# A change to a kernel

A Trainium2 kernel in raw Bass. Each change is traced through the code before it is run; then its result is given, and at the end why.

## The inputs

From the reference program:

~~~python
D_MODEL = 1024
BATCH = 1
SEQ = 256
DEPTH = 2
RET_HEADS = 4
RET_QK_DIM = 128
RET_V_DIM = 256
RET_CHUNK = 128
SB_HEADS = 8
SB_HEAD_DIM = 128
SB_BLOCK = 128
D_FF = 4 * D_MODEL
ROPE_BASE = 10000.0
NORM_EPS = 1e-6
GN_EPS = 1e-5
RET_QK = RET_HEADS * RET_QK_DIM
RET_V = RET_HEADS * RET_V_DIM
SB_W = SB_HEADS * SB_HEAD_DIM
IN_SIZES = (RET_QK, RET_QK, RET_V, RET_V, SB_W, SB_W, SB_W, D_MODEL, D_MODEL)
D_IN = RET_QK * 2 + RET_V * 2 + SB_W * 3 + D_MODEL * 2
DEPTH_2 = 1
D_MIX = D_MODEL
POOL_WINDOWS = (2, 4, 8, 16)
POOL_GROUPS = len(POOL_WINDOWS)
POOL_CH = 64
POOL_WIDTH = POOL_GROUPS * POOL_CH
MAX_WIN = max(POOL_WINDOWS)
HGRN_WIDTH = D_MIX - POOL_WIDTH
HGRN_HEAD_DIM = 128
HGRN_HEADS = HGRN_WIDTH // HGRN_HEAD_DIM
CHUNK = 64
D_FF_2 = 4 * D_MODEL
RMS_EPS = 1e-5
IN_WIDTH = POOL_WIDTH + 4 * HGRN_WIDTH
_drawn_inputs = setup_inputs
def setup_inputs(seed=0):
    out = dict(first_inputs(seed))
    for name, value in second_inputs(seed + 1).items():
        if name != "x":
            out[name + "_2"] = value
    return out
def setup_inputs(seed=0):
    import zlib
    import numpy as np
    out = dict(_drawn_inputs(seed))
    spreads = {}
    factors = {'hgrn_norm_g_2': 2.67}
    for name, (base, spread) in spreads.items():
        noise = np.random.default_rng([zlib.crc32(name.encode()), seed]).standard_normal(out[name].shape)
        drawn = base * np.exp(spread * noise) if base else spread * noise
        out[name] = __import__('jax').numpy.asarray(drawn.astype(out[name].dtype))
    for name, factor in factors.items():
        out[name] = (out[name] * factor).astype(out[name].dtype)
    return out
~~~

## The kernel

This version passes the check below. Parts that the changes do not touch are left out, as marked.

~~~python
import math
from contextlib import ExitStack
import numpy as np
import concourse.bass as bass
from concourse import mybir
F32 = mybir.dt.float32
F32R = mybir.dt.float32r
U32 = mybir.dt.uint32
U8 = mybir.dt.uint8
ALU = mybir.AluOpType
ACT = mybir.ActivationFunctionType
X_AXIS = mybir.AxisListType.X
P = 128
D = 1024
T = 256
TILES = T // P
KT = D // P
DEPTH = 2
HALF = 512
# ... lines 20 to 22 left out
CHUNK = 64
# ... lines 24 to 32 left out
NORM_EPS, RMS_EPS, GN_EPS = 1e-6, 1e-5, 1e-5
# ... lines 34 to 36 left out
LAYER_PIECES = MIX_PIECES + MLP_PIECES
FF_PAIRS = MLP_PIECES // 2
MIX_USES, MLP_USES, MIX2_USES = 36, FF_PAIRS, 13
LAYER_USES = MIX_USES + MLP_USES
ALL_PIECES = DEPTH * LAYER_PIECES + MIX2_PIECES - 1 + MLP_PIECES
ASIDE = "f1"
class Place:
    def __init__(self, fixed, *terms):
        self.fixed = fixed + sum(reg * stride for reg, stride in terms if isinstance(reg, int))
        self.terms = tuple(t for t in terms if not isinstance(t[0], int))
    def __add__(self, n):
        return Place(self.fixed + n, *self.terms)
    def slot(self, n):
        assert all(stride % n == 0 for _, stride in self.terms)
        return self.fixed % n
    def count(self, more=0, per=1):
        v = self.fixed // per + more
        for reg, stride in self.terms:
            v = reg * (stride // per) + v
        return v
def constants():
    f = np.float32
    half = P // 2
# ... lines 60 to 70 left out
    before = (s < t).astype(f)
# ... lines 72 to 76 left out
    for n, m in enumerate(LEVELS[:MASKED]):
        for t_back in range(TILES):
            first = np.arange(CHUNK // m) * 2 * m + t_back * m
# ... lines 80 to 85 left out
def build(nc, x, w_in, p_ret, p_sb, w_out, w_up, w_down, g_mix, g_mlp, g_final, norm_mix_g_2, w_in_2, pool_w_2,
# ... lines 87 to 89 left out
    with ctx:
# ... lines 91 to 103 left out
        HALVES = slice(0, PIECE // 2), slice(PIECE // 2, PIECE)
# ... lines 105 to 109 left out
        hT = place("hT", [P, KT, 2 * T], F32R)
        gain = place("gain", [P, 2, D], F32)
        htok_at = at[0]
        htok = place("htok", [P, TILES, D], F32)
# ... lines 114 to 117 left out
        sumsq = place("sumsq", [P, 4], F32)
# ... lines 119 to 122 left out
        row_bias = place("row_bias", [P, 2], F32)
# ... lines 124 to 132 left out
        ident, mean_w = (sq_c[:, i, :] for i in (0, 1))
# ... lines 134 to 205 left out
        LB_LOGIT, LB_EXP, LB, ONE_LESS, HNORM, PSCALE, LB_INV, LB_P = range(8)
        ps = ctx.enter_context(nc.psum_tensor("ps", [P, 8, HALF], F32))
        def sem(name):
            return ctx.enter_context(nc.semaphore(name))
# ... lines 210 to 215 left out
        consts_in, decay_in, masks_in = sem("consts_in"), sem("decay_in"), sem("masks_in")
        x_in = [sem("x_in0"), sem("x_in1")]
        ident_in, row_in, row_spread, first_half = (sem(n) for n in ("ident_in", "row_in", "row_spread", "first_half"))
        gain_in = [sem("gain_in0"), sem("gain_in1")]
        small_set = sem("small_set")
# ... lines 221 to 226 stand in the diff
        h_ready = sem("h_ready")
        h_hi, h_lo, row_sq, row_mean, row_ready = (sem(n) for n in ("h_hi", "h_lo", "row_sq", "row_mean", "row_ready"))
        h_turned = sem("h_turned")
        out_full = sem("out_full")
        down_full = sem("down_full")
# ... lines 232 to 271 left out
        def mixer_piece(k):
            return MIXER[k]
        def mixer_use(k):
            return sum(1 for name, i in MIXER[:k] if name not in ("sbv", "rv") or i % 2)
        def use_of(name, i, L):
            return Place(mixer_use(MIXER.index((name, i))), (L, LAYER_USES))
        BY_TILE = [(0, 0), (0, 1), (1, 0), (1, 1)]
        def token_bank(t, c):
            return 4 + 2 * t + c
        GATES = {"rg": 0, "ga": 4, "gb": 8, "psb": 12}
        GATE_OUT = [None] * 4 + [(0, i) for i in range(4)] + [(1, i) for i in range(4)]
        def gate_at(kind, i):
            return GATES[kind] + i
        def stages(k):
            todo = []
            for name, at_piece in (("sb_after", 9), ("sb_out", 11), ("sb_rest", 8), ("sb_logs", 7), ("sb_scores", 6)):
                for p in range(SB_H // 2):
# ... lines 289 to 351 left out
        def _(sp):
# ... lines 353 to 357 left out
            def gain_load(n, source, read=None):
                sp.wait_ge(*(read or (h_ready, n.count(1) * 4)))
# ... lines 360 to 436 left out
            first = DEPTH * LAYER_PIECES
# ... lines 438 to 450 left out
            gain_load(Place(7), final_norm_g_2, (h_ready, 8 + 4 * 5))
            ot = out.rearrange("b (n p) d -> (b n) p d", p=P)
            for t in range(TILES):
                for c in range(2):
                    half = slice(c * HALF, (c + 1) * HALF)
                    if (t, c) == BY_TILE[-1]:
                        sp.wait_ge(last_row, 1)
                    else:
                        sp.wait_ge(h_ready, 8 + 4 * 6 + 2 * t + c + 1)
                    sp.dma_start(ot[t][:, half], htok[:, t, half]).then_inc(out_sent, 16)
            sp.wait_ge(out_sent, 16 * 2 * TILES)
        @block.tensor
        def _(pe):
            def mm(o, lhsT, rhs, start, stop):
                return pe.matmul(o, lhsT, rhs, start=start, stop=stop)
# ... lines 466 to 469 left out
            def across(piece, use, moving):
# ... lines 471 to 473 left out
                for m in range(2):
                    for k in range(KT):
                        c = k * 256 + m * P
                        mm(ps[:, 2 * use.slot(2) + m, :], w_hi[:, s, c:c + P], moving[:, k, :], k == 0, False)
                pe.wait_ge(lo_ready, piece.count(1))
                for m in range(2):
                    for k in range(KT):
                        c = k * 256 + m * P
                        last = mm(ps[:, 2 * use.slot(2) + m, T:2 * T], w_lo[:, s, c:c + P], moving[:, k, 0:T], False,
                                  k == KT - 1)
                last.then_inc(piece_used, 1)
            def three(o, stationary, t, hi, lo, start, stop):
                a, b = stationary[:, t * P:(t + 1) * P], stationary[:, T + t * P:T + (t + 1) * P]
                mm(o, a, hi, start, False)
                mm(o, a, lo, False, False)
                return mm(o, b, hi, False, stop)
            def turn_tile(n, t, c):
                pe.wait_ge(h_ready, n.count(0) * 4 + (8 + 2 * t + c + 1))
                for k in range(4):
# ... lines 493 to 499 stand in the diff
                else:
                    pe.wait_ge(hi_ready, piece.count(1) * 2)
                    w = w_hi[:, piece.slot(SLOTS), :]
                if t == 0:
# ... lines 504 to 517 stand in the diff
                    w = aside_lo
                else:
                    pe.wait_ge(lo_ready, piece.count(1))
                    w = w_lo[:, piece.slot(SLOTS), :]
                for m in range(2):
                    bank = ps[:, 2 * use.slot(2) + m, T:2 * T]
# ... lines 524 to 530 stand in the diff
                between()
# ... lines 532 to 538 stand in the diff
                for k in range(2):
                    w = slice(k * D + c * HALF, k * D + (c + 1) * HALF)
                    last = three(ps[:, 4 + 2 * t + c, :], uT[:, slot, k, :], t, hi[:, w], lo[:, w],
                                 first and k == 0, last_one and k == 1)
                return last
            def down(piece, i, first, slot):
                pe.wait_ge(u_lo, i.count(1))
                for t, c in BY_TILE:
                    last = down_products(piece, slot, t, c, first, False)
                last.then_inc(piece_used, 1)
            def mlp(n, stage, piece, use, then=None):
                turn_tile(n, 1, 0)
                across_by_token(n, (piece, piece + 1), use, lambda: turn_tile(n, 1, 1), lambda: None)
                down(piece + 2, Place(0, *stage), True, 0)
                with pe.Fori(0, (FF_PAIRS - 4) // 2) as i:
                    here = Place(piece.fixed + 3, *piece.terms, (i, 4))
                    up = Place(use.fixed + 2, *use.terms, (i, 2))
                    for j in range(2):
                        across(here + 2 * j, up + j, hT)
                        down(here + (2 * j + 1), Place(1 + j, *stage, (i, 2)), False, (1 + j) % 2)
                across(piece + 27, use + 14, hT)
                across(piece + 28, use + 15, hT)
                for t in range(TILES):
                    for j, slot in enumerate((1, 0, 2)):
                        if t == 0:
                            pe.wait_ge(u_lo, Place(13 + j, *stage).count(1))
                        for c in range(2):
                            if then and (t, j, c) == (1, 2, 0):
                                turn_tile(then, 0, 0)
                                turn_tile(then, 0, 1)
# ... lines 569 to 580 left out
            def out_piece(piece, i, moving=hT):
# ... lines 582 to 596 left out
            for c in range(2):
                mm(ps[:, 2 + c, :], ones_row[0:1, :], gain_row[0:1, c * HALF:(c + 1) * HALF], True, True).then_inc(row_spread, 1)
# ... lines 599 to 602 left out
            for L in range(DEPTH):
# ... lines 604 to 608 left out
                def stage(name, i):
# ... lines 610 to 616 left out
                    elif name == "sb_after":
# ... lines 618 to 621 left out
                        for j in range(2):
                            bank = ps[:, 6 + j, :]
# ... lines 624 to 654 left out
                    elif name == "ret_var":
# ... lines 656 to 660 left out
                        mm(ps[:, 7, 0:T], mean_r, var_lo[:, :], False, True).then_inc(ret_var, 1)
                for k in range(MIX_PIECES):
# ... lines 663 to 665 left out
                    if kind in ("sbv", "rv"):
# ... lines 667 to 674 left out
                        def first_tile(j, between=None):
                            s, o = (piece + j).slot(SLOTS), ps[:, 2 * use.slot(2), :]
                            pe.wait_ge(h_hi, at_start + 1 + j)
                            for half in range(2):
                                pe.wait_ge(hi_ready, (piece + j).count(0) * 2 + 1 + half)
                                for part in range(2):
                                    if part:
                                        pe.wait_ge(h_lo, at_start + 1 + j)
                                    for kk in (2 * half, 2 * half + 1):
                                        mm(o, hT[:, 4 * j + kk, part * T:part * T + P], w_hi[:, s, kk * HALF:(kk + 1) * HALF],
                                           (j, kk, part) == (0, 0, 0), False)
                            if between:
                                between()
                            pe.wait_ge(lo_ready, (piece + j).count(1))
                            for kk in range(4):
                                mm(o, hT[:, 4 * j + kk, 0:P], w_lo[:, s, kk * HALF:(kk + 1) * HALF], False, (j, kk) == (1, 3))
                        if i % 2 == 0:
                            pe.wait_ge(pair_free, use.count(1))
                        if k == 0:
                            at_start = mixer_norm.count(0) * 4
                            def turn_second():
                                turn_tile(mixer_norm, 1, 0)
                                turn_tile(mixer_norm, 1, 1)
                            first_tile(0)
                            first_tile(1, turn_second)
                            pe.wait_ge(h_lo, at_start + 3)
                            products(0, 1, 0)
                            products(0, 1, 1).then_inc(piece_used, 1)
                            pe.wait_ge(h_lo, at_start + 4)
# ... lines 704 to 718 left out
                    else:
# ... lines 720 to 722 left out
                            pe.wait_ge(sb_lo, Place(3, (L, 4)).count(1))
                        across(piece, use, {"pret": retT, "psb": sbT}.get(kind, hT))
                    for s in stages(k):
                        stage(*s)
                mlp(Place(1, (L, 2)), ((L, FF_PAIRS),), Place(MIX_PIECES, (L, LAYER_PIECES)),
# ... lines 728 to 736 stand in the diff
                for m in range(2):
                    o = ps[:, 2 * use.slot(2) + m, 0:T]
                    for k in range(KT):
                        c = k * 256 + m * P
                        mm(o, hi[:, c:c + P], hT[:, k, 0:T], k == 0, False)
                        mm(o, hi[:, c:c + P], hT[:, k, T:2 * T], False, False)
                        last = mm(o, lo[:, c:c + P], hT[:, k, 0:T], False, k == KT - 1)
                    if m == 0:
                        between()
                last.then_inc(piece_used, 1)
            def pairs(kind, i):
                if kind == "diag":
                    pe.wait_ge(f_k, 2 * (i + 1))
                    pe.wait_ge(silu_done, i + 1)
                    for j in range(4):
                        h, t = 2 * i + j // 2, j % 2
                        last = mm(ps[:, 4 + i, j * P:(j + 1) * P], hk[:, t, h, :], hq[:, t, h, :], True, True)
                elif kind == "level":
# ... lines 755 to 763 left out
                    for h in range(HG_H if i else 0):
                        last = mm(o[:, h * P:(h + 1) * P].rearrange("p (t b m) -> p t b m", t=TILES, m=m),
                                  k_level(i)[:, 0, h, :], later_queries(i, h), True, True)
                    for j in range(0 if i else HG_H * TILES):
                        h, t = j // TILES, j % TILES
                        queries = qp[:, t, h, :].rearrange("p (b two) -> p b two", two=2)[:, :, 1 - t]
                        last = mm(o[:, j * CHUNK:(j + 1) * CHUNK], hk[:, t, h, :], queries, True, True)
                elif kind == "cross":
# ... lines 772 to 776 left out
                    for h in range(HG_H):
                        last = mm(o[:, h * P:(h + 1) * P], k_cross[:, h, :], qp[:, 1, h, :], True, True)
                last.then_inc(pairs_full, 1)
            def slot(n):
                for kind, i in PAIR_SLOTS.get(n, ()):
                    if kind == "out":
                        pe.wait_ge(placed_act, CROSS - MASKED + 1)
                        for r in range(DIAGS):
                            for j in range(2):
                                h = 2 * r + j
                                o, c = ps[:, 4 + r, j * T:(j + 1) * T], slice(h * P, (h + 1) * P)
                                mm(o[:, 0:P], hv[:, 0, c], st[:, 0, h, :], True, True)
                                mm(o[:, P:T], hv[:, 0, c], cross[:, h, :], True, False)
                                last = mm(o[:, P:T], hv[:, 1, c], st[:, 1, h, :], False, True)
                            last.then_inc(o_full, 1)
                    elif kind == "mean":
                        pe.wait_ge(pool_step, 9)
                        pe.wait_ge(pool_w_in, 16 * len(WINDOWS))
                        for b in range(2):
                            last = mm(ps[:, 7, b * T:(b + 1) * T], pool_w[:, b, :], pmix[:, b, :], True, True)
                        last.then_inc(pool_full, 1)
                        for r in range(DIAGS):
                            pe.wait_ge(o_copied, r + 1)
                            pe.wait_ge(o_squared, r + 1)
                            mm(ps[:, 4 + r, :], mean_w, o_square[:, 2 * r:2 * r + 2, :], True, True).then_inc(o_mean, 1)
                    else:
                        pairs(kind, i)
# ... lines 804 to 829 left out
        def _(act):
            def convert(piece):
                s = piece.slot(SLOTS)
                act.wait_ge(raw_in[s], piece.count(1, SLOTS) * 16)
                for half in HALVES:
                    act.activation(w_hi[:, s, half], raw[:, s, half], ACT.Copy).then_inc(hi_ready, 1)
            def carry_cross(piece, use):
# ... lines 837 to 841 left out
                act.activation(carry[:, use.slot(2), :, :], ps[:, b:b + 2, T:2 * T], ACT.Copy).then_inc(pair_act, 1)
            def square_sum(n, m, t, c):
                act.wait_ge(x_ready, n.count(0) * 4 + (2 * t + c + 1))
                half = slice(c * HALF, (c + 1) * HALF)
                if t:
                    act.wait_ge(sq_ready, m.count(0) * 4 + c + 1)
                act.activation(junk[:, c, :], xs[:, t, half], ACT.Square, scale=D ** -0.5,
                               accum_out=sumsq[:, 2 * t + c:2 * t + c + 1]).then_inc(sq_ready, 1)
            def inverse_root(n, t, bias):
                c = slice(t, t + 1)
                act.activation(rstd[:, c], sumsq[:, 2 * t + 1:2 * t + 2], ACT.Ln, bias=bias).then_inc(root_log, 1)
                act.wait_ge(root_log, 2 * n + t + 1)
                act.activation(rstd[:, c], rstd[:, c], ACT.Exp, scale=-0.5).then_inc(rstd_ready, 1)
            def norm_root(n, m, t):
                act.wait_ge(sq_ready, m.count(0) * 4 + 2 * (t + 1))
                act.wait_ge(mean_ready, m.count(0) * 2 + (t + 1))
                inverse_root(n, t, meansq[:, t:t + 1])
            def first_root(t):
                act.wait_ge(x_ready, 2 * (t + 1))
                if t:
                    act.wait_ge(sq_ready, 2)
# ... lines 863 to 866 left out
            def turned_hi(h, t, c, step=1):
                act.wait_ge(h_turned, h.count(0) * 4 + (2 * t + c + 1))
                act.activation(hT[:, 4 * c:4 * c + 4, t * P:(t + 1) * P],
                               ps[:, token_bank(t, c), :].rearrange("p (k c) -> p k c", c=P)[:, :, ::step],
                               ACT.Copy).then_inc(h_hi, 1)
            def mlp(n, h, stage, piece, use, more, aside=False):
# ... lines 873 to 892 left out
                if aside:
                    act.wait_ge(aside_in, 16)
                    act.activation(aside_hi[:, HALVES[0]], aside_raw[:, HALVES[0]], ACT.Copy)
                    act.activation(aside_hi[:, HALVES[1]], aside_raw[:, HALVES[1]], ACT.Copy).then_inc(aside_hi_ready, 1)
# ... lines 897 to 904 left out
            for L in range(DEPTH):
# ... lines 906 to 916 left out
                else:
                    first_root(0)
                    act.wait_ge(first_half, 16)
                    act.activation(w_hi[:, 0, HALVES[0]], raw[:, 0, HALVES[0]], ACT.Copy).then_inc(hi_ready, 1)
                    turned_hi(mixer_norm, 0, 0)
                    act.wait_ge(raw_in[0], 16)
                    act.activation(w_hi[:, 0, HALVES[1]], raw[:, 0, HALVES[1]], ACT.Copy).then_inc(hi_ready, 1)
# ... lines 924 to 929 left out
                def stage(name, i):
                    pair, head = Place(i, (L, SB_H // 2)), Place(i, (L, RET_H))
                    if name == "sb_scores":
# ... lines 933 to 935 left out
                        act.activation(soft[:, :, :], soft[:, :, :], ACT.Ln, bias=1.0).then_inc(softplus, 1)
                    elif name == "sb_rest":
                        act.wait_ge(neg_log_rest, pair.count(1))
                        act.activation(rest_hi[:, :, :], zs[:, :, :], ACT.Copy).then_inc(rest_rounded, 1)
# ... lines 940 to 942 left out
                    elif name == "sb_out":
                        act.wait_ge(sb_out, pair.count(1))
                        act.activation(sbT[:, 2 * i:2 * i + 2, 0:T],
                                       ps[:, 6, :].rearrange("p (j t) -> p j t", j=2), ACT.Copy).then_inc(sb_hi, 1)
# ... lines 947 to 950 left out
                    elif name == "ret_var":
                        act.wait_ge(ret_var, head.count(1))
                        act.activation(rrstd[:, :], ps[:, 7, 0:T], ACT.Ln, bias=gn_eps[:, 0:1]).then_inc(ret_log, 1)
                        act.wait_ge(ret_log, head.count(1))
                        act.activation(rrstd[:, :], rrstd[:, :], ACT.Exp, scale=-0.5).then_inc(ret_rstd, 1)
                for k in range(MIX_PIECES):
# ... lines 957 to 959 left out
                    if kind in ("sbv", "rv"):
                        if i % 2 == 1:
                            act.wait_ge(piece_used, piece.count(SLOTS + 1))
                            b = ps[:, 2 * use.slot(2), :]
                            if kind == "sbv":
                                act.activation(sbv[:, 0, HALF * (i // 2):HALF * (i // 2 + 1)], b,
                                               ACT.Copy).then_inc(pair_act, 1)
# ... lines 967 to 973 left out
                    if kind in ("rg", "ga", "gb") and gate_at(kind, i) or (kind, i) == ("psb", 0):
# ... lines 975 to 978 left out
                        o = z if g is None else gates[:, g[0], 2 * g[1]:2 * g[1] + 2, :]
                        act.activation(o, z, ACT.Exp, scale=-1.0).then_inc(gate_sig, 1)
                    if kind in ("rg", "ga", "gb"):
                        z = gtmp[gate_at(kind, i) % 2][:, :, :]
                        act.wait_ge(gate_clamped, gate.count(1))
                        act.activation(z, z, ACT.Exp, scale=-1.0).then_inc(gate_exp, 1)
                        act.wait_ge(gate_exp, gate.count(1))
                        act.activation(z, z, ACT.Ln, bias=1.0).then_inc(gate_soft, 1)
# ... lines 987 to 989 left out
                    for name, j in stages(k):
                        if name == "rotate":
                            act.wait_ge(pair_free, use_of(("rq", "rk")[j], 1, L).count(3))
                            act.activation(swapped(j)[0:P // 2], retqkv[P // 2:P, :, j, :], ACT.Copy)
                            act.activation(swapped(j)[P // 2:P], retqkv[0:P // 2, :, j, :], ACT.Copy).then_inc(turned, 1)
# ... lines 995 to 998 left out
            first, use0 = DEPTH * LAYER_PIECES, DEPTH * LAYER_USES
            def wide_square(t, c):
                q = slice(c * HALF, (c + 1) * HALF)
                act.wait_ge(wide_ready, 2 * t + c + 1)
                act.activation(wide_sq[:, t, q], wide[:, t, q], ACT.Square, scale=D ** -0.5,
# ... lines 1004 to 1012 stand in the diff
                act.activation(v, wide_sums[:, 2 * t + 1:2 * t + 2], ACT.Ln, bias=b).then_inc(wide_log, 1)
                act.wait_ge(wide_log, t + 1)
                act.activation(v, v, ACT.Exp, scale=-0.5).then_inc(wide_root, 1)
            for t in range(TILES):
                square_sum(Place(4), Place(2), t, 0)
                wide_square(t, 0)
                square_sum(Place(4), Place(2), t, 1)
                wide_inverse(t)
# ... lines 1021 to 1027 stand in the diff
                act.wait_ge(rstd_ready, 2 * 2 + (t + 1))
                act.activation(xs[:, t, :], wide[:, t, :], ACT.Copy, scale=rstd[:, t:t + 1]).then_inc(x_ready, 2)
            def taken(piece, use, o, width=T):
                act.wait_ge(piece_used, piece.count(SLOTS + 1))
                b = 2 * use.slot(2)
                act.activation(o, ps[:, b:b + 2, 0:width], ACT.Copy).then_inc(pair_act, 1)
            def taken_by_tile(piece, use, o):
                act.wait_ge(piece_used, piece.count(SLOTS + 1))
                b = 2 * use.slot(2)
                act.activation(o, ps[:, b:b + 2, 0:T].rearrange("p h (t c) -> p h t c", t=TILES),
                               ACT.Copy).then_inc(pair_act, 1)
            def taken_in_order(piece, use, o):
                act.wait_ge(piece_used, piece.count(SLOTS + 1))
                b = 2 * use.slot(2)
                act.activation(o[:, :, 0:P], ps[:, b:b + 2, 0:P], ACT.Copy)
                act.activation(o[:, :, P:T], ps[:, b:b + 2, P:T][:, :, ::-1], ACT.Copy).then_inc(pair_act, 1)
            def forget(i):
                z, e = hz[:, :, 2 * i:2 * i + 2, :], he[:, :, 2 * i:2 * i + 2, :]
                act.wait_ge(f_clamped, i + 1)
                act.activation(e, z, ACT.Exp, scale=-1.0).then_inc(f_exp, 1)
                act.wait_ge(f_exp, i + 1)
                act.activation(z, e, ACT.Ln, bias=1.0).then_inc(f_soft, 1)
                act.wait_ge(f_soft, i + 1)
                act.activation(z, z, ACT.Exp, scale=-1.0).then_inc(f_sig, 1)
            def forget_bound(i):
                act.wait_ge(f_k, 2 * (i + 1))
                for h in (2 * i, 2 * i + 1):
                    act.activation(hz[:, :, h, :], hz[:, :, h, :], ACT.Identity, scale=hcol[:, ONE_LESS, h:h + 1],
                                   bias=hcol[:, LB, h:h + 1]).then_inc(f_done, 1)
            def silu(n):
                act.wait_ge(silu_clamped, n + 1)
                act.activation(htmp[:, :, :], htmp[:, :, :], ACT.Exp, scale=-1.0).then_inc(silu_exp, 1)
                act.wait_ge(silu_exp, n + 1)
                act.activation(htmp[:, :, :], htmp[:, :, :], ACT.Ln, bias=1.0).then_inc(silu_soft, 1)
                act.wait_ge(silu_soft, n + 1)
                act.activation(htmp[:, :, :], htmp[:, :, :], ACT.Exp, scale=-1.0).then_inc(silu_sig, 1)
            def gate_scale(i):
                act.wait_ge(silu_done, DIAGS + i + 1)
                for h in (2 * i, 2 * i + 1):
                    act.activation(hg[:, h, :], hg[:, h, :], ACT.Copy, scale=hcol[:, HNORM, h:h + 1]).then_inc(g_scaled, 1)
            def carry_keys(n):
# ... lines 1069 to 1076 left out
                if n == CROSS - 1:
                    act.activation(k_cross[:, :, m:P], k_level(n)[:, 1, :, m:P], ACT.Copy).then_inc(k_odd, 1)
# ... lines 1079 to 1082 left out
            def put(n):
                act.wait_ge(pairs_full, DIAGS + n + 1)
                o = ps[:, pair_bank(n):pair_bank(n) + 2, :].rearrange("p b c -> p (b c)")[:, 0:HG_H * P]
                if n == CROSS:
                    act.activation(cross[:, :, :], o.rearrange("p (h c) -> p h c", c=P), ACT.Copy).then_inc(placed_act, 1)
# ... lines 1088 to 1097 left out
            def scale_rows(r):
                act.wait_ge(o_mean, r + 1)
                v = o_scale[:, 2 * r:2 * r + 2, :]
                act.activation(v, ps[:, 4 + r, :].rearrange("p (h t) -> p h t", h=2), ACT.Ln, scale=T / P,
                               bias=rms_eps[:, 0:1]).then_inc(o_log, 1)
                act.wait_ge(o_log, r + 1)
                act.activation(v, v, ACT.Exp, scale=-0.5).then_inc(o_rstd, 1)
            def round_rows(r):
                act.wait_ge(o_gated, r + 1)
                act.activation(yT[:, 2 + 2 * r:4 + 2 * r, 0:T], o_square[:, 2 * r:2 * r + 2, :], ACT.Copy).then_inc(o_hi, 1)
            for k in range(MIX2_PIECES):
# ... lines 1109 to 1145 left out
                if k == 11:
                    act.wait_ge(pool_full, 1)
                    act.wait_ge(cols_in, 64)
                    for b in range(2):
                        act.activation(yT[:, b, 0:T], ps[:, 7, b * T:(b + 1) * T], ACT.Copy,
                                       scale=hcol[:, PSCALE, b:b + 1]).then_inc(pool_hi, 1)
# ... lines 1152 to 1178 left out
        def _(pool):
# ... lines 1180 to 1250 left out
            first = DEPTH * LAYER_PIECES
# ... lines 1252 to 1270 left out
        def _(dve):
            def convert(piece, halves=(0, 1)):
                s = piece.slot(SLOTS)
                for n in halves:
                    half = HALVES[n]
# ... lines 1276 to 1280 left out
            def split_lo(o, hi, value):
                return dve.tensor_tensor(o, value, hi.bitcast(F32), ALU.subtract)
# ... lines 1283 to 1299 left out
            def turned_lo(h, t, c, step=1):
                dve.wait_ge(h_hi, h.count(0) * 4 + (2 * t + c + 1))
                split_lo(hT[:, 4 * c:4 * c + 4, T + t * P:T + (t + 1) * P], hT[:, 4 * c:4 * c + 4, t * P:(t + 1) * P],
                         ps[:, token_bank(t, c), :].rearrange("p (k c) -> p k c", c=P)[:, :, ::step]).then_inc(h_lo, 1)
# ... lines 1304 to 1374 left out
            for L in range(DEPTH):
# ... lines 1376 to 1410 left out
                def stage(name, i):
# ... lines 1412 to 1440 left out
                    elif name == "rotate":
# ... lines 1442 to 1445 left out
                        dve.tensor_tensor(tmp, tmp, rope_c[:, 1:2, :].to_broadcast([P, RET_H, T]), ALU.mult).then_inc(rope_sin, 1)
                        dve.wait_ge(rope_cos, part.count(1))
                        dve.wait_ge(rope_sin, part.count(1))
                        dve.tensor_tensor(v, v, tmp, ALU.add).then_inc(rope_done, 1)
                    elif name == "ret_scores":
                        dve.wait_ge(ret_scores, head.count(1))
                        dve.wait_ge(decay_in, 16)
                        dve.tensor_tensor(rs[:, :], ps[:, 4, 0:CAUSAL], decay_c[:, i, :], ALU.mult).then_inc(ret_decayed, 1)
                    elif name == "ret_out":
                        dve.wait_ge(ret_squared, head.count(1))
                        dve.wait_ge(gate_done, head.count(1))
                        dve.tensor_tensor(ry[:, i % 2, :, :], ps[:, 5, :].rearrange("p (e t) -> p e t", e=2),
                                          gr[:, 2 * i:2 * i + 2, :], ALU.mult).then_inc(ret_gated, 1)
                    elif name == "ret_var":
# ... lines 1460 to 1462 left out
                        dve.tensor_tensor(y, y, rrstd[:, :].unsqueeze(1).to_broadcast([P, 2, T]), ALU.mult).then_inc(ret_normed, 1)
# ... lines 1464 to 1466 left out
                        split_lo(retT[:, 2 * i:2 * i + 2, T:2 * T], retT[:, 2 * i:2 * i + 2, 0:T], y).then_inc(ret_lo, 1)
# ... lines 1468 to 1475 left out
                for k in range(MIX_PIECES):
# ... lines 1477 to 1479 left out
                    if kind in ("sbv", "rv"):
                        if i % 2 == 1:
                            dve.wait_ge(pair_act, use.count(1))
                            bank = 2 * use.slot(2)
                            if kind == "sbv":
                                dve.tensor_copy(sbv[:, 1, HALF * (i // 2):HALF * (i // 2 + 1)],
                                                ps[:, bank + 1, :]).then_inc(pair_free, 1)
                            else:
                                b = ps[:, bank:bank + 2, :].rearrange("p t (h c) -> p t h c", h=2)
                                sums = v_sums[:, :].rearrange("p (t h) -> p t h", t=TILES)
                                dve.tensor_reduce(sums, b, X_AXIS, ALU.add).then_inc(v_summed, 1)
# ... lines 1491 to 1507 left out
                    elif kind in ("psb", "pret"):
# ... lines 1509 to 1522 left out
                        if kind == "psb":
                            dve.tensor_tensor(gates[:, 1, rows, :], gates[:, 1, rows, :], branch,
                                              ALU.mult).then_inc(branch_b, 1)
                        else:
                            dve.tensor_tensor(branch, gates[:, 0, rows, :], branch,
                                              ALU.mult).then_inc(branch_a, 1)
                            dve.wait_ge(branch_a, part.count(1))
                            dve.tensor_tensor(branch, gates[:, 1, rows, :], branch,
                                              ALU.add).then_inc(merged, 1)
                            dve.wait_ge(merged, part.count(1))
                            dve.tensor_copy(hT[:, rows, 0:T], branch).then_inc(merged_hi, 1)
                            dve.wait_ge(merged_hi, part.count(1))
                            split_lo(hT[:, rows, T:2 * T], hT[:, rows, 0:T], branch).then_inc(merged_lo, 1)
# ... lines 1536 to 1558 left out
            first, use0 = DEPTH * LAYER_PIECES, DEPTH * LAYER_USES
            dve.wait_ge(gain_in[0], 3 * 16)
            def wide_sum(t, c):
                q = quarter(t, c)
                down_sum(Place(3), Place(3), Place(1), Place(first - MLP_PIECES), t, c)
                dve.wait_ge(x_ready, 4 * 4 + (2 * t + c + 1))
                dve.tensor_tensor(wide[:, t, q], xs[:, t, q], gain[:, 0, q], ALU.mult).then_inc(wide_ready, 1)
            def wide_gained(t, c):
                q = quarter(t, c)
# ... lines 1568 to 1573 stand in the diff
                    q = quarter(t, c)
                    dve.wait_ge(row_gained, 8 + (2 * t + c + 1))
                    dve.tensor_scalar(htok[:, t, q], htok[:, t, q], wide_scale[:, t:t + 1], None,
# ... lines 1577 to 1582 stand in the diff
            turned_lo(Place(4), 0, 0)
# ... lines 1584 to 1593 stand in the diff
                z = hz[:, :, 2 * i:2 * i + 2, :]
                if i < 2:
                    dve.wait_ge(pair_act, use.count(1))
                    b = 2 * use.slot(2)
                    dve.tensor_tensor(by_head(hz, i), ps[:, b:b + 2, 0:T].rearrange("p h (t c) -> p h t c", t=TILES),
                                      carry[:, use.slot(2), :, :].rearrange("p h (t c) -> p h t c", t=TILES),
                                      ALU.add).then_inc(pair_free, 1)
# ... lines 1601 to 1605 left out
            def keys(i):
# ... lines 1607 to 1609 left out
                for h in (2 * i, 2 * i + 1):
                    dve.scalar_tensor_tensor(out=hk[:, :, h, :], in0=he[:, :, h, :], scalar=hcol[:, ONE_LESS, h:h + 1],
                                             in1=hz[:, :, h, :], op0=ALU.mult, op1=ALU.mult).then_inc(f_k, 1)
            def span(n):
# ... lines 1614 to 1618 left out
                dve.tensor_tensor(spans[n][:, :, :, :].rearrange("p t h b -> p (t h b)"), two[:, :, 0], two[:, :, 1],
                                  ALU.mult).then_inc(span_done, 1)
            def next_keys(n):
# ... lines 1622 to 1631 left out
                if n == CROSS - 1:
                    dve.tensor_tensor(k_cross[:, :, 0:m], k_level(n)[:, 0, :, 0:m],
                                      spans[n][:, 0, :, 1:2].to_broadcast([P, HG_H, m]), ALU.mult).then_inc(k_even, 1)
                else:
                    for half in range(2):
# ... lines 1637 to 1647 left out
            def silu_out(n, v):
                dve.wait_ge(silu_sig, n + 1)
                dve.tensor_tensor(v, v, beside(v), ALU.mult).then_inc(silu_done, 1)
            def first_query(i):
# ... lines 1652 to 1654 left out
                dve.tensor_tensor(qp[:, :, h2, :], hq[:, :, h2, :], hz[:, :, h2, :], ALU.mult).then_inc(q_ready, 1)
            def next_query(n):
# ... lines 1657 to 1661 left out
                if n == CROSS - 1:
                    q = qp[:, 1, :, 0:m]
                    dve.tensor_tensor(q, q, spans[n][:, 1, :, 1:2].to_broadcast([P, HG_H, m]),
                                      ALU.mult).then_inc(q_ready, 1)
                else:
                    q = blocks(qp, m, 1)
                    dve.tensor_tensor(q, q, other(n, 0), ALU.mult).then_inc(q_ready, 1)
            def put_diagonal(r):
                dve.wait_ge(pairs_full, r + 1)
                dve.tensor_tensor(by_head(st, r), ps[:, 4 + r, :].rearrange("p (h t c) -> p h t c", t=TILES, c=P),
                                  ident.unsqueeze(1).unsqueeze(1).to_broadcast([P, 2, TILES, P]),
                                  ALU.mult).then_inc(placed_dve, 1)
# ... lines 1674 to 1687 left out
            def window(j):
# ... lines 1689 to 1695 left out
                dve.tensor_tensor(pads[:, j + 1, b, PAD:], pads[:, j, b, PAD:], pads[:, j, b, PAD - w:PAD + T - w],
                                  ALU.add).then_inc(pool_step, 1)
            def pool_means():
                dve.wait_ge(pool_step, 4)
                for g in range(len(WINDOWS)):
                    rows = slice(64 * (g % 2), 64 * (g % 2) + 64)
                    dve.tensor_tensor(pmix[rows, g // 2, :], pads[rows, g + 1, g // 2, PAD:],
                                      counts_c[rows, g // 2, :], ALU.mult).then_inc(pool_step, 1)
# ... lines 1704 to 1706 left out
            def normed(r):
# ... lines 1708 to 1710 left out
                dve.tensor_tensor(v, v, o_scale[:, 2 * r:2 * r + 2, :], ALU.mult).then_inc(o_normed, 1)
            def gated(r):
# ... lines 1713 to 1717 left out
                dve.tensor_tensor(o[:, :, P:T], v[:, :, P:T][:, :, ::-1], hg[:, hs, P:T][:, :, ::-1],
                                  ALU.mult).then_inc(o_gated, 1)
# ... lines 1720 to 1835 left out
~~~

## The check

Each version is built for the chip and then run in the instruction-level simulator with its race detector on. The run must end, and the outputs must be finite and agree with the reference within bounds. A version can fail by a data race, a semaphore race, a deadlock, NaN or inf, wrong values, a read of memory that it has not written, or a refusal by the build. The simulator fills memory that was never written with NaN and refuses most reads of bytes that still belong to an earlier tile. The race detector takes semaphore waits and drains, with what follows from them, as order. Queue order serves between TensorE's matmuls and transposes, except in the row-tile case below; on another engine it does not order a compute instruction's write after an earlier compute instruction's read, whatever the distance. It also counts as data races, when nothing orders them, two engines on one PSUM bank and 32-partition quadrant, reads included; two matmuls from different row tiles of one tiling mode into one bank and quadrant; and two Pool instructions in which different Q7 cores both read or both write the same 16 partitions, the cores being counted from each operand's start partition. A wait on an engine's compute instruction covers its earlier compute instructions. Most reads of SBUF or PSUM bytes last written under another tensor's name are refused, padding included.

## Change 1, to the kernel above

~~~diff
--- before.py
+++ after.py
@@ -221,6 +221,7 @@
         x_ready, row_gained = sem("x_ready"), sem("row_gained")
         sq_ready = sem("sq_ready")
         wide_ready, wide_sq_ready, wide_step = (sem(n) for n in ("wide_ready", "wide_sq_ready", "wide_step"))
+        first_turned, first_hi, first_lo = (sem(n) for n in ("first_turned", "first_hi", "first_lo"))
         mean_ready = sem("mean_ready")
         rstd_ready, root_log, wide_bias, wide_log, wide_root = (
             sem(n) for n in ("rstd_ready", "root_log", "wide_bias", "wide_log", "wide_root"))
@@ -493,7 +494,13 @@
                     last = pe.transpose(ps[:, token_bank(t, c), k * P:(k + 1) * P],
                                         htok[:, t, c * HALF + k * P:c * HALF + (k + 1) * P], ident)
                 last.then_inc(h_turned, 1)
-            def hi_products(piece, use, t, turned_at=None):
+            def turn_in_steps():
+                pe.wait_ge(h_ready, 4 * 4 + (8 + 2 + 1))
+                for k in range(4):
+                    last = pe.transpose(ps[:, token_bank(1, 0), k * P:(k + 1) * P], htok[:, 1, k * P:(k + 1) * P], ident)
+                    if k % 2:
+                        last.then_inc(*((h_turned, 1) if k == 3 else (first_turned, 1)))
+            def hi_products(piece, use, t, turned_at=None, stepped=False):
                 if piece is ASIDE:
                     pe.wait_ge(aside_hi_ready, 1)
                     w = aside_hi
@@ -504,14 +511,17 @@
                     pe.wait_ge(pair_free, use.count(1))
                 tokens = slice(t * P, (t + 1) * P)
                 for c in range(2):
-                    if turned_at is not None:
-                        pe.wait_ge(h_lo, turned_at + 3 + c)
-                    for m in range(2):
-                        bank = ps[:, 2 * use.slot(2) + m, :].rearrange("p (s t) -> p s t", s=2)
-                        for k in range(4 * c, 4 * c + 4):
-                            both = hT[:, k, :].rearrange("p (s t) -> p s t", s=2)
-                            mm(bank[:, :, tokens], w[:, k * 256 + m * P:k * 256 + (m + 1) * P],
-                               both[:, :, tokens], t == 0 and k == 0, False)
+                    for first in ((4 * c, 4 * c + 2) if stepped and not c else (4 * c,)):
+                        if stepped and first == 0:
+                            pe.wait_ge(first_lo, 1)
+                        elif turned_at is not None:
+                            pe.wait_ge(h_lo, turned_at + 3 + c)
+                        for m in range(2):
+                            bank = ps[:, 2 * use.slot(2) + m, :].rearrange("p (s t) -> p s t", s=2)
+                            for k in range(first, first + 2 if stepped and not c else first + 4):
+                                both = hT[:, k, :].rearrange("p (s t) -> p s t", s=2)
+                                mm(bank[:, :, tokens], w[:, k * 256 + m * P:k * 256 + (m + 1) * P],
+                                   both[:, :, tokens], t == 0 and k == 0, False)
             def lo_products(piece, use):
                 if piece is ASIDE:
                     pe.wait_ge(aside_lo_ready, 1)
@@ -524,7 +534,7 @@
                     for k in range(KT):
                         last = mm(bank, w[:, k * 256 + m * P:k * 256 + (m + 1) * P], hT[:, k, 0:T], False, k == KT - 1)
                 last.then_inc(*((aside_used, 1) if piece is ASIDE else (piece_used, 1)))
-            def across_by_token(n, pieces, use, between, after):
+            def across_by_token(n, pieces, use, between, after, stepped=False):
                 turned_at = n.count(0) * 4
                 pe.wait_ge(h_lo, turned_at + 2)
                 hi_products(pieces[0], use, 0)
@@ -532,7 +542,7 @@
                 hi_products(pieces[1], use + 1, 0)
                 after()
                 for j in range(2):
-                    hi_products(pieces[j], use + j, 1, None if j else turned_at)
+                    hi_products(pieces[j], use + j, 1, None if j else turned_at, stepped and not j)
                     lo_products(pieces[j], use + j)
             def down_products(piece, slot, t, c, first, last_one):
                 hi, lo = split_ready(piece)
@@ -728,9 +738,9 @@
                     Place(MIX_USES, (L, LAYER_USES)), Place(2 * L + 2))
             first, use0 = DEPTH * LAYER_PIECES, DEPTH * LAYER_USES
             def turn_other():
-                turn_tile(Place(4), 1, 0)
+                turn_in_steps()
                 turn_tile(Place(4), 1, 1)
-            across_by_token(Place(4), (Place(first), ASIDE), Place(use0), lambda: None, turn_other)
+            across_by_token(Place(4), (Place(first), ASIDE), Place(use0), lambda: None, turn_other, True)
             def joined(piece, use, between):
                 hi, lo = split_ready(piece)
                 pe.wait_ge(pair_free, use.count(1))
@@ -1004,9 +1014,6 @@
                                accum_out=wide_sums[:, 2 * t + c:2 * t + c + 1]).then_inc(wide_sq_ready, 1)
             def wide_inverse(t):
                 v, b = wide_scale[:, t:t + 1], row_bias[:, t:t + 1]
-                act.wait_ge(wide_step, 2 * (t + 1))
-                act.wait_ge(sq_ready, 8 + 2 * (t + 1))
-                act.activation(b, sumsq[:, 2 * t + 1:2 * t + 2], ACT.Identity, scale=RMS_EPS, bias=b).then_inc(wide_bias, 1)
                 wide_square(t, 1)
                 act.wait_ge(wide_bias, t + 1)
                 act.wait_ge(wide_sq_ready, 2 * (t + 1))
@@ -1021,7 +1028,14 @@
                 if t == 0:
                     turned_hi(Place(4), 0, 0)
                     turned_hi(Place(4), 0, 1)
-            turned_hi(Place(4), 1, 0, -1)
+            for k in (0, 2):
+                if k:
+                    act.wait_ge(h_turned, 4 * 4 + 3)
+                else:
+                    act.wait_ge(first_turned, 1)
+                half = act.activation(hT[:, k:k + 2, P:T], ps[:, token_bank(1, 0), :].rearrange("p (k c) -> p k c", c=P)[:, k:k + 2, ::-1],
+                                      ACT.Copy)
+                half.then_inc(*((h_hi, 1) if k else (first_hi, 1)))
             turned_hi(Place(4), 1, 1, -1)
             convert(ring_piece(2))
             for t in range(TILES):
@@ -1568,6 +1582,12 @@
                 dve.wait_ge(wide_ready, 2 * t + c + 1)
                 dve.wait_ge(gain_in[1], 3 * 16)
                 dve.tensor_tensor(htok[:, t, q], wide[:, t, q], gain[:, 1, q], ALU.mult).then_inc(row_gained, 1)
+            def wide_eps(t):
+                b = row_bias[:, t:t + 1]
+                dve.wait_ge(wide_step, 2 * (t + 1))
+                dve.wait_ge(sq_ready, 8 + 2 * (t + 1))
+                dve.scalar_tensor_tensor(out=b, in0=sumsq[:, 2 * t + 1:2 * t + 2], scalar=RMS_EPS, in1=b,
+                                         op0=ALU.mult, op1=ALU.add).then_inc(wide_bias, 1)
             def wide_rows(t):
                 dve.wait_ge(wide_root, t + 1)
                 for c in range(2):
@@ -1577,6 +1597,7 @@
                                       ALU.mult).then_inc(h_ready, 1)
             wide_sum(0, 0)
             wide_sum(0, 1)
+            wide_eps(0)
             wide_gained(0, 0)
             wide_gained(0, 1)
             wide_rows(0)
@@ -1584,10 +1605,18 @@
             turned_lo(Place(4), 0, 1)
             wide_sum(1, 0)
             wide_sum(1, 1)
+            wide_eps(1)
             wide_gained(1, 0)
             wide_gained(1, 1)
             wide_rows(1)
-            turned_lo(Place(4), 1, 0, -1)
+            for k in (0, 2):
+                if k:
+                    dve.wait_ge(h_hi, 4 * 4 + 3)
+                else:
+                    dve.wait_ge(first_hi, 1)
+                half = split_lo(hT[:, k:k + 2, T + P:2 * T], hT[:, k:k + 2, P:T],
+                                ps[:, token_bank(1, 0), :].rearrange("p (k c) -> p k c", c=P)[:, k:k + 2, ::-1])
+                half.then_inc(*((h_lo, 1) if k else (first_lo, 1)))
             turned_lo(Place(4), 1, 1, -1)
             convert(ring_piece(2))
             def forget_in(i, use):
~~~

### Trace

1. Hunks in order.
 - Semaphores: adds `first_turned`, `first_hi`, `first_lo`.
 - PE: adds `turn_in_steps`, four transposes of `htok[:, 1, ...]` into `token_bank(1, 0)`, with `first_turned` raised after k=1 and `h_turned` after k=3.
 - PE: `hi_products` gains `stepped`. The c=0 half may split into k 0..1 behind `first_lo` and k 2..3 behind `h_lo`.
 - PE: `across_by_token` passes `stepped and not j`.
 - PE: `turn_other` calls `turn_in_steps()`, and the call passes True.
 - ACT: `wide_inverse` loses two waits and the `row_bias` activation.
 - ACT: `turned_hi(Place(4), 1, 0, -1)` becomes two half reads of that bank, raising `first_hi` and `h_hi`.
 - DVE: adds `wide_eps`, called for t=0 and t=1, which writes `row_bias` and raises `wide_bias`.
 - DVE: `turned_lo(Place(4), 1, 0, -1)` becomes two half subtractions, raising `first_lo` and `h_lo`.

2. Counts of `turn_in_steps`. The old call waited for `h_ready` at 4*4 + (8 + 2*1 + 0 + 1) = 27. The new one waits for `4 * 4 + (8 + 2 + 1)` = 27. At k=1, `k % 2` is true and k is not 3, so `first_turned` becomes 1. At k=3, `h_turned` rises by one, to 16+3 = 19, the number ACT waits for. The sources are columns k*128 to (k+1)*128 of `htok[:, 1]`, as with c=0 before. Every count matches.

3. Which bank is it? `token_bank(t, c)` returns `4 + 2 * t + c`, so (1, 0) gives 6. Each transpose fills 128 fp32 columns of bank 6: k=0 columns 0..127, k=1 128..255, k=2 256..383, k=3 384..511. All four share one 2 KiB bank, and a 128-wide transpose reaches all four quadrants.

4. Can ACT read bank 6 while PE still writes it? PE runs transposes k=0 and k=1 (raising `first_turned`), then k=2 and k=3, with no wait between them. ACT's first trip is k=0: `act.wait_ge(first_turned, 1)`, then an activation reading `ps[:, token_bank(1, 0), :]` restricted to `[:, k:k + 2, ::-1]`, that is columns 0..255 of bank 6.
 - The wait orders that read after transposes 0 and 1 only.
 - Transposes 2 and 3 need nothing from ACT, and ACT has not waited for `h_turned` at 19, which comes on the second trip.
 - ACT's preceding instructions are the t=1 `square_sum`, `wide_square` and `wide_inverse` calls. None of their printed waits names a PE increment later than the k=1 transpose, and `h_turned` 19 is first awaited after this read.
 - The reverse order, ACT's read before transpose 2, would need a PE wait there on `first_hi` or on an increment that follows from it. PE has none; its next related wait is `first_lo`, after all the transposes.
 So ACT's read and PE's writes k=2, k=3 are unordered in bank 6 on quadrants 0..3. The columns are disjoint, but the Trainium skill's page on PSUM says to guard by bank and quadrant, since disjoint columns of one bank still collide. The check counts that pair as a data race.

5. Does the DVE side add a second one? DVE's first trip waits `first_hi` 1 and reads columns 0..255 of bank 6 as the value of `split_lo`. ACT's second trip waits only `h_turned` 19, then reads columns 256..511 of bank 6. ACT does not wait for `first_lo`, and DVE does not wait for `h_hi` 19 before its first half. Two engines therefore read one bank without order, which the check also counts. DVE's first read is likewise unordered with transposes 2 and 3: `first_hi` follows from `first_turned` alone.
 DVE's second trip waits `h_hi` 4*4+3 = 19, so it comes after both ACT reads and all four transposes. That trip is ordered.

6. Data into `hT`. ACT writes `hT[:, 0:2, P:T]` then `hT[:, 2:4, P:T]`, reading its half with the token axis reversed as step -1 did. DVE writes `hT[:, 0:2, T + P:2 * T]` and then 2:4. Shapes are [128, 2, 128] on all operands. DVE takes one PSUM input and one SBUF input, within the rule of at most one tensor from PSUM.

7. `hi_products` on the stepped call: j=0, t=1, turned_at=16.
 - c=0, first=0: waits `first_lo` 1, m=0..1, k=0..1.
 - c=0, first=2: waits `h_lo` 19, k=2..3.
 - c=1: the tuple is `(4,)`, waits `h_lo` 20, k=4..7.
 The start flag is `t == 0 and k == 0`, false throughout. All eight k are covered once for each m. For j=1, turned_at is None and `stepped` is False; c=0 takes k=0..3 and c=1 takes k=4..7. With `stepped` False elsewhere the loop is the old one. `first` is local to the function, so the outer `first` is untouched.

8. `wide_eps`. Operands: in0 `sumsq[:, 2t+1]`, immediate `RMS_EPS`, in1 and out `row_bias[:, t]`, all [128, 1] fp32 in SBUF from partition 0. It computes sumsq*eps + b, as the removed activation did. Waits removed from ACT are `wide_step` 2(t+1) and `sq_ready` 8+2(t+1); both reappear on DVE. The ACT reader of b still waits `wide_bias` t+1, raised once per call.

9. Could it deadlock? For t=0, DVE needs `sq_ready` 10, from ACT's `square_sum(.., 0, 1)`. ACT reaches it after `wide_square(0, 0)`, which needs `wide_ready` 1 from `wide_sum(0, 0)`, earlier on DVE. ACT then needs `wide_ready` 2 from `wide_sum(0, 1)`, also before `wide_eps(0)`. For t=1 the numbers are `sq_ready` 12 and `wide_ready` 3 and 4, in the same arrangement. The producer of `wide_step` is in left-out lines, so nothing is claimed about it; the printed waits form no cycle.

10. Weighing. Values, counts and operand forms hold up. The fault lies in bank 6: `first_turned` lets ACT read the bank while PE still has two transposes to write there, with no ordering edge in either direction. DVE's first read against ACT's second read is a further pair. The first is met earliest and its missing order does not depend on timing. The forecast is a data race on a PSUM bank.

Verdict before the run: it fails with a data race (chance of passing: 3 in 100).

### Result

The version failed with a data race.

~~~text
PsumBankConflict: PSUM bank conflict (core 0): Activation READ(ps) and the earlier PE WRITE(ps) both use PSUM bank 6, partitions 0-31, and nothing orders them: the earlier instruction is PE instruction #4785 and engine Activation is only synchronized with PE instructions through #4783.
Prior Instruction I-4889 :  PE Matmult out=[dt.float32@ps_set+3456:[[4096, 128], [1, 128]]] in=[dt.float32@sq_c_73_set:[[512, 128], [1, 128]], dt.float32@htok_55_set+1408:[[2048, 128], [1, 128]]] start_tensor_calc=True stop_tensor_calc=True is_transpose=True tile_size=(128, 128) tile_position=(0, 0)  update:S[h_turned]++1
Current Instruction I-7182 : ACT Activation wait:S[first_turned]>=1 out=[dt.float32r@hT_53_set+128:[[4096, 128], [512, 2], [1, 128]]] in=[dt.float32@ps_set+3199:[[4096, 128], [128, 2], [-1, 128]], 0, 1, 0] func=ActivationFunctionType.Copy  update:S[first_hi]++1
~~~

## Trying a fix

Steps 4 and 5 found this. PE #4785, `ps_set+3456`, is the k=3 transpose (bank 6, column 384); `first_turned` synchronizes Activation only through #4783, k=1. A repair must separate the halves by bank: delaying `first_turned` would undo the stepping. Bank 4 is free after `h_lo` 18.

~~~diff
--- before.py
+++ after.py
@@ -498,5 +498,5 @@
                 pe.wait_ge(h_ready, 4 * 4 + (8 + 2 + 1))
                 for k in range(4):
-                    last = pe.transpose(ps[:, token_bank(1, 0), k * P:(k + 1) * P], htok[:, 1, k * P:(k + 1) * P], ident)
+                    last = pe.transpose(ps[:, token_bank(1 - k // 2, 0), k * P:(k + 1) * P], htok[:, 1, k * P:(k + 1) * P], ident)
                     if k % 2:
                         last.then_inc(*((h_turned, 1) if k == 3 else (first_turned, 1)))
@@ -1034,5 +1034,5 @@
                 else:
                     act.wait_ge(first_turned, 1)
-                half = act.activation(hT[:, k:k + 2, P:T], ps[:, token_bank(1, 0), :].rearrange("p (k c) -> p k c", c=P)[:, k:k + 2, ::-1],
+                half = act.activation(hT[:, k:k + 2, P:T], ps[:, token_bank(1 - k // 2, 0), :].rearrange("p (k c) -> p k c", c=P)[:, k:k + 2, ::-1],
                                       ACT.Copy)
                 half.then_inc(*((h_hi, 1) if k else (first_hi, 1)))
@@ -1616,5 +1616,5 @@
                     dve.wait_ge(first_hi, 1)
                 half = split_lo(hT[:, k:k + 2, T + P:2 * T], hT[:, k:k + 2, P:T],
-                                ps[:, token_bank(1, 0), :].rearrange("p (k c) -> p k c", c=P)[:, k:k + 2, ::-1])
+                                ps[:, token_bank(1 - k // 2, 0), :].rearrange("p (k c) -> p k c", c=P)[:, k:k + 2, ::-1])
                 half.then_inc(*((h_lo, 1) if k else (first_lo, 1)))
             turned_lo(Place(4), 1, 1, -1)
~~~

Chunks 0 and 1 stay in bank 6; chunks 2 and 3 move to bank 4 at the same columns. `across_by_token` waits for `h_lo` 18 first, so tile 0's reads of bank 4 are over. Each half then passes PE, ACT, DVE in order in its own bank. The later `diag` writes wait for `f_k`, behind both DVE reads. Counts stay unchanged. The remaining risk is a left-out user of bank 4 or a left-out dependency of `wide_step`. Chance of passing: 91 in 100.

The patched version passed the check.

The pass confirms that separate banks remove the reported conflict, and that no further fault is left in the patched version for the check; the patched version was not run on a chip. It cures the fault: each bank's reads now follow all of its writes. No wait was added and no part of the change is given up; the price is bank 4, occupied again until DVE's second read. Separate banks are not the only repair, as the try has it: a PE wait on `first_lo` before the k=2 transpose would also order every access to bank 6, but it would hold the last two transposes back until DVE's first read is over.

## Why change 1 failed

The rule comes from the check and the message: two engines on one PSUM bank and 32-partition quadrant need an order, even at different columns. Before the change, `h_turned` rose once, after the k=3 transpose, and `turned_hi` waited for it.

On a chip the results could be wrong if the two accesses overlap in time: the Trainium skill's page on PSUM reports that an overlapping TensorE write and ScalarE read in one bank and quadrant raise `PSUM_COLLISION` and mostly return wrong data.

The trace in hindsight. The forecast was right, and step 4 decided it. Step 5's further pairs, DVE's first read against transposes 2 and 3 and against ACT's second read, follow from the code, but the message does not name them; the patched version has neither, as the second half is in bank 4. Its pass, with `wide_eps` and the stepped waits unchanged, bears out steps 7 to 9 for the simulator, including the `wide_step` producer that step 9 left open.

To carry over. When one semaphore increment is split so that a reader may start on part of a PSUM bank, check whether the producer still writes that bank and quadrant afterwards without waiting for the reader, and whether a second reading engine is ordered with the first; disjoint columns do not separate two engines.
